# A change to a kernel

A Trainium2 kernel in Tile for eight cores. Each change is traced through the code before it is run; then its result is given, and at the end why.

## The inputs

From the reference program:

~~~python
D_MODEL = 1024
BATCH = 1
SEQ = 1024
DEPTH = 1
PLE_DIM = 256
GRID_W = 64
H_DIFF = 4
DH_DIFF = 64
DV_DIFF = 2 * DH_DIFF
H_NA = 8
DH_NA = 64
WIN_R = 8
WIN_C = 16
N_BUCKETS = 32
MAX_DIST = 128
Q_BLOCK = 128
W_A = H_DIFF * DV_DIFF
W_B = H_NA * DH_NA
D_MIX = W_A + W_B
SPLITS = (
    2 * H_DIFF * DH_DIFF,
    2 * H_DIFF * DH_DIFF,
    W_A,
    W_A,
    W_B,
    W_B,
    W_B,
    W_B,
)
D_IN = sum(SPLITS)
EPS = 1e-6
NEG = -1e30
kernel_name = "hybrid_diffattn_natten_encoder_layer"
_first_inputs = setup_float32
_narrow_inputs = setup_float32
~~~

The reference program's inputs, by name, type and shape, before any split over the cores:

~~~text
x: bfloat16 [1, 1024, 1024]
p: bfloat16 [1, 1, 1024, 256]
norm_g: bfloat16 [1, 1024]
w_in: bfloat16 [1, 1024, 4096]
w_out: bfloat16 [1, 1024, 1024]
q_norm_a: bfloat16 [1, 64]
k_norm_a: bfloat16 [1, 64]
lam_q1: bfloat16 [1, 64]
lam_k1: bfloat16 [1, 64]
lam_q2: bfloat16 [1, 64]
lam_k2: bfloat16 [1, 64]
subln_g: bfloat16 [1, 128]
t5_bias: bfloat16 [32, 4]
q_norm_b: bfloat16 [1, 64]
k_norm_b: bfloat16 [1, 64]
na_rpb: bfloat16 [1, 8, 15, 31]
w_ple_gate: bfloat16 [1, 1024, 1024]
w_ple_proj: bfloat16 [1, 256, 1024]
~~~

## The kernel

This version passes the check below.

~~~python
import ml_dtypes
import numpy as np
import concourse.bass as bass
import concourse.tile as tile
from concourse import mybir
from concourse.libnrt import PhysicalAddress, get_dma_mask_from_physical, logical_to_physical_core_id
from contextlib import ExitStack
F32 = mybir.dt.float32
BF16 = mybir.dt.bfloat16
F16 = mybir.dt.float16
ACT = mybir.ActivationFunctionType
ALU = mybir.AluOpType
GROUPS = [list(range(8))]
EPS = 1e-6
NEG = -1e30
BUCKET_STARTS = [
    (-1023, 15), (-90, 14), (-63, 13), (-45, 12), (-31, 11), (-22, 10), (-15, 9), (-11, 8),
    (-7, 7), (-6, 6), (-5, 5), (-4, 4), (-3, 3), (-2, 2), (-1, 1), (0, 0), (1, 17), (2, 18),
    (3, 19), (4, 20), (5, 21), (6, 22), (7, 23), (8, 24), (12, 25), (16, 26), (23, 27),
    (32, 28), (46, 29), (64, 30), (91, 31),
]
def input_shard_spec():
    return {
        "x": (None, ("core_a", "core_b", "hbm"), None),
        "p": (None, None, ("core_a", "core_b", "hbm"), None),
        "t5_bias": (None, ("core_a", "core_b")),
        "na_rpb": (None, ("core_a", "core_b", "hbm"), None, None),
    }
def _onehot():
    m = np.zeros((32, 2048), np.float32)
    rel = np.arange(2048) - 1024
    rel[0] = -1023
    bucket = np.zeros(2048, np.int64)
    for start, b in BUCKET_STARTS:
        bucket[rel >= start] = b
    m[bucket, np.arange(2048)] = 1.0
    return m
def _na_masks():
    col = np.zeros((128, 2, 40), np.float32)
    row = np.zeros((128, 12), np.float32)
    for ri in range(4):
        for ci in range(32):
            q = ri * 32 + ci
            for half, base in ((0, max(ci - 8, 0)), (1, min(ci, 24))):
                for cj in range(40):
                    if not base <= cj < base + 16:
                        col[q, half, cj] = NEG
            for j in range(12):
                if not 0 <= j - ri < 8:
                    row[q, j] = NEG
    return np.concatenate([col.reshape(128, 80), row], axis=1)
def kernel(tc, ins, outs):
    nc = tc.nc
    out = outs[0]
    x = ins["x"][0]
    w_in = ins["w_in"][0]
    w_out = ins["w_out"][0]
    w_gate = ins["w_ple_gate"][0]
    w_proj = ins["w_ple_proj"][0]
    p_in = ins["p"][0, 0]
    onehot_d = nc.inline_tensor(_onehot().astype(ml_dtypes.bfloat16), name="onehot")
    blk = np.kron(np.eye(2), np.ones((64, 64))).astype(np.float32)
    cst_d = nc.inline_tensor(np.concatenate([np.eye(128), blk, _na_masks()], axis=1).astype(ml_dtypes.bfloat16), name="cst_d")
    pid = nc.partition_id()
    head = pid // 2
    half = pid % 2
    LW = 1984
    l_dram = nc.dram_tensor("l_line", (128, LW), BF16)
    rpb_dram = nc.dram_tensor("rpb_line", (32, 560), BF16)
    with ExitStack() as es:
        cst = es.enter_context(tc.sbuf_pool(name="cst", bufs=1))
        wk = es.enter_context(tc.sbuf_pool(name="wk", bufs=2))
        ps = es.enter_context(tc.psum_pool(name="ps", bufs=2))
        nc.scalar.preload_act_table_set("natural_log_exp_and_others")
        def bank(shape, dt=F32, name="b"):
            return ps.tile(shape, dt, tag="b", bufs=4, name=name)
        def pair(shape, dt=F32, name="a"):
            return ps.tile(shape, dt, tag="a", bufs=2, name=name)
        wv = w_in.rearrange("(c p) n -> p c n", p=128)
        xr = cst.tile([128, 1024], BF16, name="xr")
        nc.sync.dma_start(out=xr[:], in_=x[:, :])
        consts = cst.tile([128, 348], BF16, name="consts")
        nc.scalar.dma_start(out=consts[:], in_=cst_d[:, :])
        g8 = cst.tile([8, 128], BF16, name="g8")
        nc.scalar.dma_start(out=g8[:], in_=ins["norm_g"][0].rearrange("(c p) -> c p", p=128))
        wB = cst.tile([128, 8, 256], BF16, name="wB")
        wA = cst.tile([128, 8, 512], BF16, name="wA")
        for dst, src in ((0, 2048), (64, 2560), (128, 3072), (192, 3584)):
            nc.sync.dma_start(out=wB[:, :, dst:dst + 64], in_=wv[:, :, bass.ds(pid * 64 + src, 64)])
        zrow = cst.tile([32, 64], BF16, name="zrow")
        nc.gpsimd.memset(zrow[:], 0.0)
        nc.scalar.dma_start(out=rpb_dram[:, 0:32], in_=zrow[:, 0:32])
        nc.scalar.dma_start(out=rpb_dram[:, 497:560], in_=zrow[:, 0:63])
        nc.scalar.dma_start(out=rpb_dram[:, 32:497], in_=ins["na_rpb"][0].rearrange("h a b -> h (a b)").to_broadcast([32, 465]))
        onehot_b = cst.tile([32, 2048], BF16, name="onehot_b")
        nc.sync.dma_start(out=onehot_b[:], in_=onehot_d[:, :])
        t5_t = cst.tile([32, 1], BF16, name="t5_t")
        nc.sync.dma_start(out=t5_t[:], in_=ins["t5_bias"][:, :])
        gvec = cst.tile([128, 4], BF16, name="gvec")
        for t, nm, lo in ((2, "q_norm_b", 0), (2, "k_norm_b", 64), (1, "k_norm_a", 0), (1, "k_norm_a", 64),
                          (0, "q_norm_a", 0), (0, "q_norm_a", 64)):
            nc.sync.dma_start(out=gvec[lo:lo + 64, t:t + 1], in_=ins[nm][0].rearrange("(p o) -> p o", o=1))
        t4 = cst.tile([128, 12, 48], BF16, name="t4")
        for ri in range(4):
            off = 32 + (3 - ri) * 31 + 15 - 8
            rb = rpb_dram[0:1, off:off + 1]
            nc.sync.dma_start(out=t4[32 * ri:32 * ri + 32], in_=bass.AP(rb.tensor, rb.offset, [[559, 32], [31, 12], [1, 48]]))
        KA, VA, QA, ZA = 0, 128, 256, 384
        for dst, src in ((KA, 512), (VA, 1024), (QA, 0), (ZA, 1536)):
            nc.sync.dma_start(out=wA[:, :, dst:dst + 128], in_=wv[:, :, bass.ds(head * 128 + src, 128)])
        gsub = cst.tile([128, 1], BF16, name="gsub")
        nc.sync.dma_start(out=gsub[:], in_=ins["subln_g"][0].rearrange("(p o) -> p o", o=1))
        lam_in = cst.tile([128, 4, 64], BF16, name="lam_in")
        for j, nm in enumerate(("lam_q1", "lam_k1", "lam_q2", "lam_k2")):
            nc.sync.dma_start(out=lam_in[:, j, :], in_=ins[nm][0:1, :].to_broadcast([128, 64]))
        ident = consts[:, 0:128]
        blk_b = consts[:, 128:256]
        masks = consts[:, 256:348]
        eps_t = cst.tile([128, 1], F32, name="eps_t")
        nc.vector.memset(eps_t[:], EPS)
        epss_t = cst.tile([128, 1], F32, name="epss_t")
        nc.vector.memset(epss_t[:], EPS * 2.0 ** -80)
        sh_t = cst.tile([128, 1], F32, name="sh_t")
        nc.vector.memset(sh_t[:], float(-40 * np.log(2.0)))
        one_t = cst.tile([128, 1], F32, name="one_t")
        nc.vector.memset(one_t[:], 1.0)
        zero_t = cst.tile([128, 1], F32, name="zero_t")
        nc.vector.memset(zero_t[:], 0.0)
        ones_b = cst.tile([128, 128], BF16, name="ones_b")
        nc.gpsimd.memset(ones_b[:], 1.0)
        qb = cst.tile([128, 1024], F16, name="qb")
        kb = cst.tile([128, 1024], F16, name="kb")
        k1 = cst.tile([128, 1024], F16, name="k1")
        k2 = cst.tile([128, 1024], F16, name="k2")
        nc.gpsimd.memset(qb[64:128, :], 0.0)
        nc.gpsimd.memset(kb[64:128, :], 0.0)
        nc.gpsimd.memset(k1[64:128, :], 0.0)
        nc.gpsimd.memset(k2[0:64, :], 0.0)
        prn = [[cst.tile([128, 360 if t in (0, 3) else 480], BF16, name="prn%d%d" % (t, c)) for c in range(2)] for t in range(4)]
        for c in range(2):
            nc.gpsimd.memset(prn[0][c][:, 320:360], 0.0)
            nc.gpsimd.memset(prn[1][c][:, 440:480], 0.0)
            nc.gpsimd.memset(prn[2][c][:, 440:480], 0.0)
            nc.gpsimd.memset(prn[3][c][:, 0:40], 0.0)
        identh = cst.tile([128, 128], F16, name="identh")
        nc.vector.tensor_copy(identh[:], ident)
        gps = bank([128, 8], BF16, name="gps")
        nc.tensor.transpose(gps[:], g8[:], ident[0:8, 0:8])
        gf = cst.tile([128, 8], F32, name="gf")
        nc.vector.tensor_copy(gf[:], gps[:])
        ss = cst.tile([128, 2], F32, name="ss")
        sqa = wk.tile([128, 512], BF16, tag="sqa", name="sqa")
        nc.scalar.activation(sqa[:], xr[:, 0:512], ACT.Square, bias=zero_t[:], accum_out=ss[:, 0:1])
        sqb = wk.tile([128, 512], BF16, tag="sqa", name="sqb")
        nc.vector.tensor_tensor_reduce(out=sqb[:], in0=xr[:, 512:1024], in1=xr[:, 512:1024], scale=1.0, scalar=0.0,
                                       op0=ALU.mult, op1=ALU.add, accum_out=ss[:, 1:2])
        sst = cst.tile([128, 1], F32, name="sst")
        nc.vector.tensor_tensor(sst[:], ss[:, 0:1], ss[:, 1:2], ALU.add)
        rstd = cst.tile([128, 1], F32, name="rstd")
        nc.scalar.activation(rstd[:], sst[:], ACT.Ln, bias=eps_t[:], scale=1.0 / 1024)
        nc.scalar.activation(rstd[:], rstd[:], ACT.Exp, bias=zero_t[:], scale=-0.5)
        xs = cst.tile([128, 1024], F16, name="xs")
        xTab = cst.tile([128, 2, 8, 4, 128], F16, tag="xT", name="xTab")
        xTa, xTb = xTab[:, 0], xTab[:, 1]
        xn = [cst.tile([128, 4, 128], F16, name="xn%d" % h) for h in range(2)]
        for h in range(2):
            if h:
                nc.scalar.activation(xs[:, 512:1024], xr[:, 512:1024], ACT.Copy, scale=rstd[:, 0:1])
            else:
                nc.vector.tensor_scalar(xs[:, 0:512], xr[:, 0:512], rstd[:, 0:1], None, ALU.mult)
        for h in range(2):
            pt = bank([128, 4, 128], F16, name="pt")
            for c in range(4):
                nc.tensor.transpose(pt[:, c, :], xs[:, 512 * h + 128 * c:512 * h + 128 * (c + 1)], identh[:])
            for c in range(4):
                if c % 2:
                    nc.scalar.activation(xn[h][:, c, :], pt[:, c, :], ACT.Copy, scale=gf[:, 4 * h + c:4 * h + c + 1])
                else:
                    nc.vector.tensor_scalar(xn[h][:, c, :], pt[:, c, :], gf[:, 4 * h + c:4 * h + c + 1], None, ALU.mult)
        with tc.collective(replica_groups=GROUPS, shared_outs=[xTa, xTb], sems=2) as cc:
            ia = cc.remote_dma_broadcast_einops(xTa.rearrange("p r c t -> p r (c t)"), xn[0][:].rearrange("p c t -> p (c t)"), remote_sem=cc.sems[0], repeat="R p f -> S p R f")
            ib = cc.remote_dma_broadcast_einops(xTb.rearrange("p r c t -> p r (c t)"), xn[1][:].rearrange("p c t -> p (c t)"), remote_sem=cc.sems[1], repeat="R p f -> S p R f")
            cc.wait_inc(cc.sems[0], ia, acquire=[xTa])
            cc.wait_inc(cc.sems[1], ib, acquire=[xTb])
        t5_b = cst.tile([32, 128], BF16, name="t5_b")
        nc.vector.tensor_copy(t5_b[:], t5_t[:].to_broadcast([32, 128]))
        lrow = cst.tile([128, 2048], BF16, tag="lrow", name="lrow")
        for j in range(4):
            lps = bank([128, 512], name="lps")
            nc.tensor.matmul(lps[:], lhsT=t5_b[:], rhs=onehot_b[:, 512 * j:512 * (j + 1)], start=True, stop=True)
            if j % 2:
                nc.scalar.copy(lrow[:, 512 * j:512 * (j + 1)], lps[:])
            else:
                nc.vector.tensor_copy(lrow[:, 512 * j:512 * (j + 1)], lps[:])
        nc.sync.dma_start(out=l_dram[:, :], in_=lrow[:, bass.ds(64 - 64 * half, LW)])
        strip = cst.tile([128, 1792], BF16, name="strip")
        for lo, off in ((0, 192), (64, 64 * LW + 64)):
            base = l_dram[0:1, 0:1]
            nc.sync.dma_start(out=strip[lo:lo + 64], in_=bass.AP(base.tensor, base.offset + off, [[LW - 1, 64], [1, 1792]]))
        wos = cst.tile([128, 1024], BF16, name="wos")
        nc.sync.dma_start(out=wos[:], in_=w_out[bass.ds(pid * 128, 128), :])
        wg = cst.tile([128, 8, 1024], BF16, tag="wg", name="wg")
        nc.sync.dma_start(out=wg[:], in_=w_gate.rearrange("(c p) n -> p c n", p=128))
        po = cst.tile([128, 256], BF16, name="po")
        nc.sync.dma_start(out=po[:], in_=p_in[:, :])
        wp = cst.tile([128, 2, 1024], BF16, name="wp")
        nc.sync.dma_start(out=wp[:], in_=w_proj.rearrange("(c p) n -> p c n", p=128))
        wo = cst.tile([128, 8, 1024], BF16, name="wo")
        nc.sync.dma_start(out=wo[:], in_=w_out.rearrange("(c p) n -> p c n", p=128))
        bias_na = cst.tile([128, 2, 2, 12, 40], BF16, name="bias_na")
        for c in range(2):
            o = 8 if c == 0 else 0
            nc.vector.tensor_tensor(bias_na[:, c, 0], t4[:, :, o:o + 40],
                                    masks[:, 40 * c:40 * c + 40].unsqueeze(1).to_broadcast([128, 12, 40]), ALU.add)
            nc.vector.tensor_tensor(bias_na[:, c, 1], bias_na[:, c, 0],
                                    masks[:, 80:92].unsqueeze(2).to_broadcast([128, 12, 40]), ALU.add)
        gs = cst.tile([128, 4], F32, name="gs")
        nc.vector.tensor_scalar(gs[:, 0:1], gvec[:, 0:1], 0.125, None, ALU.mult)
        nc.vector.tensor_copy(gs[:, 1:2], gvec[:, 1:2])
        nc.vector.tensor_scalar(gs[0:64, 2:3], gvec[0:64, 2:3], 0.125, None, ALU.mult)
        nc.vector.tensor_copy(gs[64:128, 2:3], gvec[64:128, 2:3])
        gqa8, gkaf, gqb8 = gs[:, 0:1], gs[:, 1:2], gs[:, 2:3]
        gsub8 = cst.tile([128, 1], F32, name="gsub8")
        def xTc(c):
            return (xTa if c < 4 else xTb), c % 4
        def xhalf(c, sh):
            t, cc_ = xTc(c)
            return t[:, 4 * sh:4 * sh + 4, cc_, :]
        def xown(c):
            t, cc_ = xTc(c)
            return t[:, :, cc_, bass.ds(half * 64, 64)]
        def acc(pp, w, col, rhs_of, cs):
            for c in cs:
                nc.tensor.matmul(pp, lhsT=w[:, c, col:col + 128], rhs=rhs_of(c), start=(c == 0), stop=(c == 7))
        def qknorm(pp, gv, writes):
            sq = wk.tile([128, 512], BF16, tag="sqn", name="sqn")
            nc.scalar.activation(sq[:], pp, ACT.Square, bias=zero_t[:])
            yield
            sp = bank([128, 512], name="sp")
            nc.tensor.matmul(sp[:], lhsT=blk_b, rhs=sq[:], start=True, stop=True)
            rs = wk.tile([128, 512], F32, tag="rsn", name="rsn")
            nc.scalar.activation(rs[:], sp[:], ACT.Ln, bias=eps_t[:], scale=1.0 / 64)
            nc.scalar.activation(rs[:], rs[:], ACT.Exp, bias=zero_t[:], scale=-0.5)
            for dst, lo, hi, *v in writes:
                f = v[0] if v else (lambda a: a)
                nc.vector.scalar_tensor_tensor(dst, f(pp[lo:hi]), gv[lo:hi], f(rs[lo:hi]), ALU.mult, ALU.mult)
            yield
        def silu(dst, pp, lo, hi, gv=None):
            zc = wk.tile([128, 512], F32, tag="zc", name="zc")
            nc.vector.tensor_scalar(zc[lo:hi], pp, -60.0, None, ALU.max)
            e = wk.tile([128, 512], F32, tag="se", name="se")
            nc.scalar.activation(e[lo:hi], zc[lo:hi], ACT.Exp, bias=zero_t[lo:hi], scale=-1.0)
            nc.scalar.activation(e[lo:hi], e[lo:hi], ACT.Ln, bias=one_t[lo:hi])
            nc.scalar.activation(e[lo:hi], e[lo:hi], ACT.Exp, bias=zero_t[lo:hi], scale=-1.0)
            if gv is None:
                nc.vector.tensor_tensor(dst, zc[lo:hi], e[lo:hi], ALU.mult)
            else:
                nc.vector.scalar_tensor_tensor(dst, zc[lo:hi], gv[lo:hi], e[lo:hi], ALU.mult, ALU.mult)
            yield
        vbT = cst.tile([64, 1024], BF16, name="vbT")
        zbs = cst.tile([64, 1024], BF16, name="zbs")
        va = cst.tile([128, 8, 128], BF16, name="va")
        qa = cst.tile([128, 512], F16, name="qa")
        zas = cst.tile([128, 512], F32, name="zas")
        def drain(*gens):
            gens = list(gens)
            while gens:
                for g in list(gens):
                    try:
                        next(g)
                    except StopIteration:
                        gens.remove(g)
        pq = pair([128, 2, 512], name="pq")
        pv_ = pair([128, 2, 512], name="pv_")
        for cs in (range(0, 4), range(4, 8)):
            for sh in range(2):
                acc(pq[:, sh, :], wB, 0, lambda c: xhalf(c, sh), cs)
            for sh in range(2):
                acc(pv_[:, sh, :], wB, 128, lambda c: xhalf(c, sh), cs)
        def bnorm(sh):
            def qwrite(c):
                dst = qb[0:64].rearrange("d (t c r w) -> d t c r w", t=4, c=2, r=4)[:, 2 * sh:2 * sh + 2, c]
                return (dst, 0, 64, lambda a: a.rearrange("d (t r c w) -> d t r c w", t=2, c=2, r=4)[:, :, :, c])
            yield from qknorm(pq[:, sh, :], gqb8, (qwrite(0), qwrite(1), (kb[0:64, 512 * sh:512 * (sh + 1)], 64, 128)))
        def bval():
            nc.vector.tensor_copy(vbT[:, :], pv_[0:64].rearrange("p a b -> p (a b)"))
            yield
            for sh in range(2):
                yield from silu(zbs[:, 512 * sh:512 * (sh + 1)], pv_[64:128, sh, :], 64, 128)
        def a_proj():
            for sh in range(2):
                pp = bank([128, 512], name="pp")
                acc(pp[:], wA, KA, lambda c: xhalf(c, sh), range(8))
                yield
                sl = slice(512 * sh, 512 * (sh + 1))
                yield from qknorm(pp, gkaf, ((k1[0:64, sl], 0, 64), (k2[64:128, sl], 64, 128)))
            pp = bank([128, 512], name="pp")
            acc(pp[:], wA, QA, xown, range(8))
            yield
            yield from qknorm(pp, gqa8, ((qa[:], 0, 128),))
            for sh in range(2):
                pv = bank([128, 4, 128], name="pv")
                for j in range(4):
                    for c in range(8):
                        t, cc_ = xTc(c)
                        nc.tensor.matmul(pv[:, j, :], lhsT=t[:, 4 * sh + j, cc_, :], rhs=wA[:, c, VA:VA + 128], start=(c == 0), stop=(c == 7))
                    if j == 1:
                        yield
                nc.vector.tensor_copy(va[:, 4 * sh:4 * sh + 4, :], pv[:])
                yield
            pp = bank([128, 512], name="pp")
            acc(pp[:], wA, ZA, xown, range(8))
            yield
            nc.vector.tensor_scalar(gsub8[:], gsub[:], 0.8, None, ALU.mult)
            yield from silu(zas[:], pp[:], 0, 128, gsub8)
        vbn = cst.tile([128, 8, 2, 64], BF16, name="vbn")
        vst = cst.tile([64, 8, 2, 120], BF16, name="vst")
        vg = vbT[:].rearrange("d (r c) -> d r c", c=64)
        CH = (0, 3, 6, 9, 4, 7, 10, 13)
        def bvals(ks):
            for k in ks:
                r = CH[k]
                for c in range(2):
                    nc.gpsimd.tensor_copy(vst[:, k, c].rearrange("d (r c) -> d r c", c=40), vg[:, r:r + 3, 24 * c:24 * c + 40])
            yield
            pvt = bank([128, 4, 2, 64], BF16, name="pvt")
            for j, k in enumerate(ks):
                for c in range(2):
                    nc.tensor.transpose(pvt[0:120, j, c, :], vst[:, k, c], ident[0:64, 0:64])
            nc.vector.tensor_copy(vbn[0:120, ks[0]:ks[0] + 4], pvt[0:120])
            yield
        yb = cst.tile([64, 1024], BF16, name="yb")
        kg = kb[:].rearrange("d (r c) -> d r c", c=64)
        ROWS = ((0, 8, 4, 0, (0, 1, 2), 0), (0, 11, 0, 1, (0, 1, 2, 3), 0),
                (4, 15, 0, 1, (4, 5, 6, 7), 0), (8, 16, 0, 0, (5, 6, 7), 40))
        def na(t):
            lo, hi, jr, kind, chunks, lead = ROWS[t]
            nr = hi - lo
            nk = nr * 40
            sp = pair([128, 2, 512], name="sna")
            l = wk.tile([128, 2], F32, tag="lna", name="lna")
            for c in range(2):
                nc.tensor.matmul(sp[:, c, 0:nk].rearrange("q (r c) -> q r c", c=40),
                                 lhsT=qb[:, 256 * t + 128 * c:256 * t + 128 * c + 128],
                                 rhs=kg[:, lo:hi, 24 * c:24 * c + 40], start=True, stop=True)
            yield
            for c in range(2):
                ns = wk.tile([128, 440], F32, tag="nsna", name="nsna")
                mx = wk.tile([128, 1], F32, tag="mxna", name="mxna")
                nc.vector.tensor_tensor_reduce(out=ns[:, 0:nk], in0=sp[:, c, 0:nk],
                                               in1=bias_na[:, c, kind, jr:jr + nr, :].rearrange("q r c -> q (r c)"),
                                               scale=-1.0, scalar=3e38, op0=ALU.add, op1=ALU.min, accum_out=mx[:])
                nc.scalar.activation(prn[t][c][:, lead:lead + nk], ns[:, 0:nk], ACT.Exp, bias=mx[:], scale=-1.0, accum_out=l[:, c:c + 1])
            yield
            rl = wk.tile([128, 2], F32, tag="rlna", name="rlna")
            nc.vector.reciprocal(rl[:], l[:])
            dg = wk.tile([128, 2, 128], BF16, tag="dgna", name="dgna")
            nc.vector.tensor_tensor(dg[:], ident.unsqueeze(1).to_broadcast([128, 2, 128]),
                                    rl[:].unsqueeze(2).to_broadcast([128, 2, 128]), ALU.mult)
            yield
            nch = len(chunks)
            pts = wk.tile([128, 2, 4, 128], BF16, tag="ptsna", name="ptsna")
            for c in range(2):
                ptp = bank([128, 4, 128], name="ptna")
                for j in range(nch):
                    nc.tensor.matmul(ptp[0:120, j, :], lhsT=prn[t][c][:, 120 * j:120 * j + 120], rhs=dg[:, c, :], start=True, stop=True)
                if c:
                    nc.scalar.copy(pts[0:120, c, 0:nch, :], ptp[0:120, 0:nch, :])
                else:
                    nc.vector.tensor_copy(pts[0:120, c, 0:nch, :], ptp[0:120, 0:nch, :])
            yield
            op = bank([64, 2, 128], name="ona")
            for c in range(2):
                for j, k in enumerate(chunks):
                    nc.tensor.matmul(op[:, c, :], lhsT=vbn[0:120, k, c, :], rhs=pts[0:120, c, j, :], start=(j == 0), stop=(j == nch - 1))
            for c in range(2):
                yv = yb[:].rearrange("d (r c) -> d r c", c=64)[:, 4 * t:4 * t + 4, 32 * c:32 * c + 32]
                zv = zbs[:].rearrange("d (r c) -> d r c", c=64)[:, 4 * t:4 * t + 4, 32 * c:32 * c + 32]
                nc.vector.tensor_tensor(yv, op[:, c].rearrange("d (r c) -> d r c", c=32), zv, ALU.mult)
            yield
        def chain(*gs_):
            for g in gs_:
                yield from g
        def lag(n, g):
            for _ in range(n):
                yield
            yield from g
        drain(bnorm(0), bnorm(1), chain(bval(), bvals((0, 1, 2, 3)), bvals((4, 5, 6, 7))),
              a_proj(), lag(4, chain(na(0), na(2))), lag(6, chain(na(1), na(3))))
        rb_ = cst.tile([64, 8, 128], BF16, name="rb_")
        with tc.collective(replica_groups=GROUPS, shared_outs=[rb_[:]], sems=1) as cc:
            i2 = cc.remote_dma_broadcast_einops(rb_[:], yb[:].rearrange("d (s f) -> d s f", s=8), remote_sem=cc.sems[0], rearrange="R p S f -> S p R f")
            cc.wait_inc(cc.sems[0], i2, acquire=[rb_[:]])
        rbc = cst.tile([128, 4, 128], BF16, name="rbc")
        rv = rb_[:].rearrange("d (h e) f -> d h e f", e=2)
        nc.sync.dma_start(out=rbc[0:64], in_=rv[:, :, 0])
        nc.sync.dma_start(out=rbc[64:128], in_=rv[:, :, 1])
        lp = cst.tile([128, 2], F32, name="lp")
        for j in range(2):
            scr = wk.tile([128, 64], F32, tag="lamscr", name="lamscr")
            nc.vector.tensor_tensor_reduce(out=scr[:], in0=lam_in[:, 2 * j, :], in1=lam_in[:, 2 * j + 1, :], scale=1.0, scalar=0.0,
                                           op0=ALU.mult, op1=ALU.add, accum_out=lp[:, j:j + 1])
        le = cst.tile([128, 2], F32, name="le")
        nc.scalar.activation(le[:], lp[:], ACT.Exp, bias=zero_t[:])
        neglam = cst.tile([128, 1], F32, name="neglam")
        nc.vector.tensor_sub(neglam[:], le[:, 1:2], le[:, 0:1])
        nc.vector.tensor_scalar(neglam[:], neglam[:], 0.2, None, ALU.subtract)
        nc.vector.tensor_scalar(neglam[:], neglam[:], 2.0 ** 96, -2.0 ** 96, ALU.min, ALU.max)
        ya = cst.tile([128, 512], BF16, name="ya")
        def diff(i):
            prs, dgs = [], []
            l = wk.tile([128, 2], F32, tag="ld", name="ld")
            for m, kk in enumerate((k1, k2)):
                sp = pair([128, 1024], name="sd")
                for j in range(2):
                    nc.tensor.matmul(sp[:, 512 * j:512 * (j + 1)], lhsT=qa[:, 128 * i:128 * (i + 1)], rhs=kk[:, 512 * j:512 * (j + 1)], start=True, stop=True)
                ns = wk.tile([128, 1024], F32, tag="nsd", name="nsd")
                mx = wk.tile([128, 1], F32, tag="mxd", name="mxd")
                nc.vector.tensor_tensor_reduce(out=ns[:], in0=sp[:], in1=strip[:, 768 - 256 * i:1792 - 256 * i],
                                               scale=-1.0, scalar=3e38, op0=ALU.add, op1=ALU.min, accum_out=mx[:])
                pr = wk.tile([128, 1024], BF16, tag="prd%d" % m, name="prd")
                nc.scalar.activation(pr[:], ns[:], ACT.Exp, bias=mx[:], scale=-1.0, accum_out=l[:, m:m + 1])
                prs.append(pr)
            yield
            rl = wk.tile([128, 2], F32, tag="rld", name="rld")
            nc.vector.reciprocal(rl[:], l[:])
            for m in range(2):
                dg = wk.tile([128, 128], BF16, tag="dgd%d" % m, name="dgd")
                if m:
                    nc.vector.tensor_scalar(dg[:], ident, rl[:, m:m + 1], neglam[:, 0:1], ALU.mult, ALU.mult)
                else:
                    nc.vector.tensor_scalar(dg[:], ident, rl[:, m:m + 1], None, ALU.mult)
                dgs.append(dg)
            at = wk.tile([128, 8, 128], BF16, tag="at", name="at")
            for g in range(2):
                ptp = bank([128, 4, 128], name="ptd")
                for j in range(4):
                    kc = 4 * g + j
                    for m in range(2):
                        nc.tensor.matmul(ptp[:, j, :], lhsT=prs[m][:, 128 * kc:128 * (kc + 1)], rhs=dgs[m][:], start=(m == 0), stop=(m == 1))
                nc.scalar.copy(at[:, 4 * g:4 * g + 4, :], ptp[:])
            yield
            o = bank([128, 128], name="o")
            for kc in range(8):
                nc.tensor.matmul(o[:], lhsT=va[:, kc, :], rhs=at[:, kc, :], start=(kc == 0), stop=(kc == 7))
            sl = slice(128 * i, 128 * (i + 1))
            sq = wk.tile([128, 128], BF16, tag="sqs", name="sqs")
            nc.scalar.activation(sq[:], o[:], ACT.Square, bias=zero_t[:], scale=2.0 ** -40)
            sp = bank([128, 128], name="sp")
            nc.tensor.matmul(sp[:], lhsT=ones_b[:], rhs=sq[:], start=True, stop=True)
            rs = wk.tile([128, 128], F32, tag="rss", name="rss")
            nc.scalar.activation(rs[:], sp[:], ACT.Ln, bias=epss_t[:], scale=1.0 / 128)
            zm = wk.tile([128, 128], F32, tag="zm", name="zm")
            nc.vector.scalar_tensor_tensor(zm[:], sp[:], 2.0 ** 48, zas[:, sl], ALU.is_lt, ALU.mult)
            nc.vector.tensor_tensor(zm[:], o[:], zm[:], ALU.mult)
            nc.scalar.activation(rs[:], rs[:], ACT.Exp, bias=sh_t[:], scale=-0.5)
            nc.vector.tensor_tensor(ya[:, sl], zm[:], rs[:], ALU.mult)
            yield
        woT = cst.tile([128, 8, 128], BF16, name="woT")
        xrT = cst.tile([128, 8, 128], BF16, name="xrT")
        pT = cst.tile([128, 2, 128], BF16, name="pT")
        wogs = cst.tile([128, 1024], BF16, name="wogs")
        wog = cst.tile([128, 8, 1024], BF16, tag="xT", name="wog")
        pjs = cst.tile([128, 1024], F32, tag="lrow", name="pjs")
        def transposed(dst, src, n):
            tp = bank([128, n, 128], BF16, name="tp")
            for c in range(n):
                nc.tensor.transpose(tp[:, c, :], src[:, 128 * c:128 * (c + 1)], ident)
            nc.vector.tensor_copy(dst[:], tp[:])
        def side():
            transposed(woT, wos, 8)
            yield
            for n in range(2):
                pw = bank([128, 512], name="pw")
                for c in range(8):
                    nc.tensor.matmul(pw[:], lhsT=woT[:, c, :], rhs=wg[:, c, 512 * n:512 * (n + 1)], start=(c == 0), stop=(c == 7))
                nc.vector.tensor_copy(wogs[:, 512 * n:512 * (n + 1)], pw[:])
                yield
            with tc.collective(replica_groups=GROUPS, shared_outs=[wog[:]], sems=1) as cc:
                inc = cc.remote_dma_broadcast_einops(wog[:], wogs[:], remote_sem=cc.sems[0], repeat="R p f -> S p R f")
                cc.wait_inc(cc.sems[0], inc, acquire=[wog[:]])
            transposed(xrT, xr, 8)
            transposed(pT, po, 2)
            yield
            for n in range(2):
                pj = bank([128, 512], name="pj")
                for c in range(2):
                    nc.tensor.matmul(pj[:], lhsT=pT[:, c, :], rhs=wp[:, c, 512 * n:512 * (n + 1)], start=(c == 0), stop=(c == 1))
                nc.vector.tensor_copy(pjs[:, 512 * n:512 * (n + 1)], pj[:])
                yield
        drain(diff(0), lag(1, diff(1)), side(), lag(2, diff(2)), lag(3, diff(3)))
        pg = pair([128, 2, 512], name="pg")
        pout = pair([128, 2, 512], name="pout")
        SL = (slice(0, 512), slice(512, 1024))
        for n in range(2):
            for c in range(8):
                nc.tensor.matmul(pg[:, n, :], lhsT=xrT[:, c, :], rhs=wg[:, c, SL[n]], start=(c == 0), stop=False)
        for n in range(2):
            for h in range(4):
                nc.tensor.matmul(pout[:, n, :], lhsT=rbc[:, h, :], rhs=wo[:, 4 + h, SL[n]], start=(h == 0), stop=False)
            for h in range(4):
                nc.tensor.matmul(pg[:, n, :], lhsT=rbc[:, h, :], rhs=wog[:, 4 + h, SL[n]], start=False, stop=False)
        ra = cst.tile([128, 8, 64], BF16, name="ra")
        with tc.collective(replica_groups=GROUPS, shared_outs=[ra[:]], sems=1) as cc:
            i1 = cc.remote_dma_broadcast_einops(ra[:], ya[:].rearrange("p (s f) -> p s f", s=8), remote_sem=cc.sems[0], rearrange="R p S f -> S p R f")
            cc.wait_inc(cc.sems[0], i1, acquire=[ra[:]])
        every_t = cst.tile([128, 2, 8, 512], BF16, tag="wg", name="every")
        every = [every_t[:, n] for n in range(2)]
        ots = [cst.tile([128, 512], BF16, name="ot%d" % n) for n in range(2)]
        for n in range(2):
            for h in range(4):
                nc.tensor.matmul(pg[:, n, :], lhsT=ra[:, 2 * h:2 * h + 2, :], rhs=wog[:, h, SL[n]], start=False, stop=(h == 3))
            for h in range(4):
                nc.tensor.matmul(pout[:, n, :], lhsT=ra[:, 2 * h:2 * h + 2, :], rhs=wo[:, h, SL[n]], start=False, stop=(h == 3))
            e = wk.tile([128, 512], F32, tag="se", name="se")
            nc.scalar.activation(e[:], pg[:, n, :], ACT.Sigmoid, bias=zero_t[:])
            x2 = wk.tile([128, 512], F32, tag="zc", name="x2")
            nc.vector.tensor_tensor(x2[:], pout[:, n, :], xr[:, SL[n]], ALU.add)
            nc.vector.tensor_tensor(e[:], e[:], pjs[:, SL[n]], ALU.mult)
            nc.vector.tensor_tensor(ots[n][:], e[:], x2[:], ALU.add)
        ov = out[0].rearrange("(r p) f -> p r f", r=8)
        with tc.collective(replica_groups=GROUPS, shared_outs=[every[0], every[1]], sems=2) as cc:
            for arm in tc.SwitchCoreId([mybir.EngineType.Pool, mybir.EngineType.SP], n=128):
                rank = arm.logical % 8
                src = arm.pa.phys
                dst = logical_to_physical_core_id(arm.logical - rank)
                pa = PhysicalAddress.from_phys(dst)
                mask = get_dma_mask_from_physical(src, dst)
                for n in range(2):
                    cc.remote_dma(every[n][:, rank, :], ots[n][:], remote_sem=cc.sems[n], pid=pa.pnc, routing_id=pa.rid, dma_engine_mask=mask)
                if rank == 0:
                    total = sum(bin(get_dma_mask_from_physical(logical_to_physical_core_id(arm.logical + r), src)).count("1") for r in range(8))
                    for n in range(2):
                        cc.wait_inc(cc.sems[n], total, acquire=[every[n]])
                    for n in range(2):
                        nc.sync.dma_start(out=ov[:, :, SL[n]], in_=every[n])
~~~

## The check

Each version is built for the chip and then run in the instruction-level simulator with its race detector on. The run must end, and the outputs must be finite and agree with the reference within bounds. A version can fail by a data race, a semaphore race, a deadlock, NaN or inf, wrong values, a read of memory that it has not written, or a refusal by the build. The simulator fills memory that was never written with NaN and refuses most reads of bytes that still belong to an earlier tile. Tile gives a tile its slot at its first write; tiles of one tag take their slots in the order in which the code first writes them, while other ready work may be reordered; a deadlock over slots is found when the kernel is built.

## Change 1, to the kernel above

~~~diff
--- before.py
+++ after.py
@@ -79,37 +79,41 @@
         wv = w_in.rearrange("(c p) n -> p c n", p=128)
         xr = cst.tile([128, 1024], BF16, name="xr")
         nc.sync.dma_start(out=xr[:], in_=x[:, :])
+        grow = cst.tile([128, 1024], BF16, name="grow")
+        nc.scalar.dma_start(out=grow[:], in_=ins["norm_g"][0:1, :].to_broadcast([128, 1024]))
         consts = cst.tile([128, 348], BF16, name="consts")
         nc.scalar.dma_start(out=consts[:], in_=cst_d[:, :])
-        g8 = cst.tile([8, 128], BF16, name="g8")
-        nc.scalar.dma_start(out=g8[:], in_=ins["norm_g"][0].rearrange("(c p) -> c p", p=128))
-        wB = cst.tile([128, 8, 256], BF16, name="wB")
-        wA = cst.tile([128, 8, 512], BF16, name="wA")
-        for dst, src in ((0, 2048), (64, 2560), (128, 3072), (192, 3584)):
-            nc.sync.dma_start(out=wB[:, :, dst:dst + 64], in_=wv[:, :, bass.ds(pid * 64 + src, 64)])
         zrow = cst.tile([32, 64], BF16, name="zrow")
         nc.gpsimd.memset(zrow[:], 0.0)
         nc.scalar.dma_start(out=rpb_dram[:, 0:32], in_=zrow[:, 0:32])
         nc.scalar.dma_start(out=rpb_dram[:, 497:560], in_=zrow[:, 0:63])
         nc.scalar.dma_start(out=rpb_dram[:, 32:497], in_=ins["na_rpb"][0].rearrange("h a b -> h (a b)").to_broadcast([32, 465]))
+        wB = cst.tile([128, 8, 256], BF16, name="wB")
+        wA = cst.tile([128, 8, 512], BF16, name="wA")
+        for dst, src in ((0, 2048), (64, 2560), (128, 3072), (192, 3584)):
+            nc.sync.dma_start(out=wB[:, :, dst:dst + 64], in_=wv[:, :, bass.ds(pid * 64 + src, 64)])
+        KA, VA, QA, ZA = 0, 128, 256, 384
+        def load_wA(dst, src):
+            nc.sync.dma_start(out=wA[:, :, dst:dst + 128], in_=wv[:, :, bass.ds(head * 128 + src, 128)])
+        load_wA(KA, 512)
         onehot_b = cst.tile([32, 2048], BF16, name="onehot_b")
-        nc.sync.dma_start(out=onehot_b[:], in_=onehot_d[:, :])
+        nc.gpsimd.dma_start(out=onehot_b[:], in_=onehot_d[:, :])
         t5_t = cst.tile([32, 1], BF16, name="t5_t")
-        nc.sync.dma_start(out=t5_t[:], in_=ins["t5_bias"][:, :])
+        nc.gpsimd.dma_start(out=t5_t[:], in_=ins["t5_bias"][:, :])
         gvec = cst.tile([128, 4], BF16, name="gvec")
         for t, nm, lo in ((2, "q_norm_b", 0), (2, "k_norm_b", 64), (1, "k_norm_a", 0), (1, "k_norm_a", 64),
                           (0, "q_norm_a", 0), (0, "q_norm_a", 64)):
-            nc.sync.dma_start(out=gvec[lo:lo + 64, t:t + 1], in_=ins[nm][0].rearrange("(p o) -> p o", o=1))
+            nc.gpsimd.dma_start(out=gvec[lo:lo + 64, t:t + 1], in_=ins[nm][0].rearrange("(p o) -> p o", o=1))
+        gsub = cst.tile([128, 1], BF16, name="gsub")
+        nc.sync.dma_start(out=gsub[:], in_=ins["subln_g"][0].rearrange("(p o) -> p o", o=1))
         t4 = cst.tile([128, 12, 48], BF16, name="t4")
         for ri in range(4):
             off = 32 + (3 - ri) * 31 + 15 - 8
             rb = rpb_dram[0:1, off:off + 1]
             nc.sync.dma_start(out=t4[32 * ri:32 * ri + 32], in_=bass.AP(rb.tensor, rb.offset, [[559, 32], [31, 12], [1, 48]]))
-        KA, VA, QA, ZA = 0, 128, 256, 384
-        for dst, src in ((KA, 512), (VA, 1024), (QA, 0), (ZA, 1536)):
-            nc.sync.dma_start(out=wA[:, :, dst:dst + 128], in_=wv[:, :, bass.ds(head * 128 + src, 128)])
-        gsub = cst.tile([128, 1], BF16, name="gsub")
-        nc.sync.dma_start(out=gsub[:], in_=ins["subln_g"][0].rearrange("(p o) -> p o", o=1))
+        load_wA(VA, 1024)
+        load_wA(QA, 0)
+        load_wA(ZA, 1536)
         lam_in = cst.tile([128, 4, 64], BF16, name="lam_in")
         for j, nm in enumerate(("lam_q1", "lam_k1", "lam_q2", "lam_k2")):
             nc.sync.dma_start(out=lam_in[:, j, :], in_=ins[nm][0:1, :].to_broadcast([128, 64]))
@@ -126,16 +130,16 @@
         nc.vector.memset(one_t[:], 1.0)
         zero_t = cst.tile([128, 1], F32, name="zero_t")
         nc.vector.memset(zero_t[:], 0.0)
-        ones_b = cst.tile([128, 128], BF16, name="ones_b")
-        nc.gpsimd.memset(ones_b[:], 1.0)
+        ones_b = cst.tile([128, 640], BF16, name="ones_b")
+        nc.vector.memset(ones_b[:], 1.0)
         qb = cst.tile([128, 1024], F16, name="qb")
         kb = cst.tile([128, 1024], F16, name="kb")
         k1 = cst.tile([128, 1024], F16, name="k1")
         k2 = cst.tile([128, 1024], F16, name="k2")
-        nc.gpsimd.memset(qb[64:128, :], 0.0)
-        nc.gpsimd.memset(kb[64:128, :], 0.0)
-        nc.gpsimd.memset(k1[64:128, :], 0.0)
-        nc.gpsimd.memset(k2[0:64, :], 0.0)
+        nc.vector.memset(qb[64:128, :], 0.0)
+        nc.vector.memset(kb[64:128, :], 0.0)
+        nc.vector.memset(k1[64:128, :], 0.0)
+        nc.vector.memset(k2[0:64, :], 0.0)
         prn = [[cst.tile([128, 360 if t in (0, 3) else 480], BF16, name="prn%d%d" % (t, c)) for c in range(2)] for t in range(4)]
         for c in range(2):
             nc.gpsimd.memset(prn[0][c][:, 320:360], 0.0)
@@ -144,39 +148,27 @@
             nc.gpsimd.memset(prn[3][c][:, 0:40], 0.0)
         identh = cst.tile([128, 128], F16, name="identh")
         nc.vector.tensor_copy(identh[:], ident)
-        gps = bank([128, 8], BF16, name="gps")
-        nc.tensor.transpose(gps[:], g8[:], ident[0:8, 0:8])
-        gf = cst.tile([128, 8], F32, name="gf")
-        nc.vector.tensor_copy(gf[:], gps[:])
-        ss = cst.tile([128, 2], F32, name="ss")
-        sqa = wk.tile([128, 512], BF16, tag="sqa", name="sqa")
-        nc.scalar.activation(sqa[:], xr[:, 0:512], ACT.Square, bias=zero_t[:], accum_out=ss[:, 0:1])
-        sqb = wk.tile([128, 512], BF16, tag="sqa", name="sqb")
-        nc.vector.tensor_tensor_reduce(out=sqb[:], in0=xr[:, 512:1024], in1=xr[:, 512:1024], scale=1.0, scalar=0.0,
-                                       op0=ALU.mult, op1=ALU.add, accum_out=ss[:, 1:2])
-        sst = cst.tile([128, 1], F32, name="sst")
-        nc.vector.tensor_tensor(sst[:], ss[:, 0:1], ss[:, 1:2], ALU.add)
-        rstd = cst.tile([128, 1], F32, name="rstd")
-        nc.scalar.activation(rstd[:], sst[:], ACT.Ln, bias=eps_t[:], scale=1.0 / 1024)
-        nc.scalar.activation(rstd[:], rstd[:], ACT.Exp, bias=zero_t[:], scale=-0.5)
-        xs = cst.tile([128, 1024], F16, name="xs")
         xTab = cst.tile([128, 2, 8, 4, 128], F16, tag="xT", name="xTab")
         xTa, xTb = xTab[:, 0], xTab[:, 1]
+        rstd = cst.tile([128, 1], F32, name="rstd")
+        sqx = wk.tile([128, 1024], BF16, tag="prd0", name="sqx")
+        nc.scalar.activation(sqx[:], xr[:], ACT.Square, bias=zero_t[:], accum_out=rstd[:])
+        xg = wk.tile([128, 1024], F32, tag="nsd", name="xg")
+        nc.vector.tensor_tensor(xg[:], xr[:], grow[:], ALU.mult)
+        nc.scalar.activation(rstd[:], rstd[:], ACT.Ln, bias=eps_t[:], scale=1.0 / 1024)
+        nc.scalar.activation(rstd[:], rstd[:], ACT.Exp, bias=zero_t[:], scale=-0.5)
+        xs = [cst.tile([128, 512], F16, name="xs%d" % h) for h in range(2)]
         xn = [cst.tile([128, 4, 128], F16, name="xn%d" % h) for h in range(2)]
-        for h in range(2):
-            if h:
-                nc.scalar.activation(xs[:, 512:1024], xr[:, 512:1024], ACT.Copy, scale=rstd[:, 0:1])
-            else:
-                nc.vector.tensor_scalar(xs[:, 0:512], xr[:, 0:512], rstd[:, 0:1], None, ALU.mult)
+        nc.vector.tensor_scalar(xs[0][:], xg[:, 0:512], rstd[:, 0:1], None, ALU.mult)
+        nc.scalar.activation(xs[1][:], xg[:, 512:1024], ACT.Copy, scale=rstd[:, 0:1])
         for h in range(2):
             pt = bank([128, 4, 128], F16, name="pt")
             for c in range(4):
-                nc.tensor.transpose(pt[:, c, :], xs[:, 512 * h + 128 * c:512 * h + 128 * (c + 1)], identh[:])
-            for c in range(4):
-                if c % 2:
-                    nc.scalar.activation(xn[h][:, c, :], pt[:, c, :], ACT.Copy, scale=gf[:, 4 * h + c:4 * h + c + 1])
-                else:
-                    nc.vector.tensor_scalar(xn[h][:, c, :], pt[:, c, :], gf[:, 4 * h + c:4 * h + c + 1], None, ALU.mult)
+                nc.tensor.transpose(pt[:, c, :], xs[h][:, 128 * c:128 * (c + 1)], identh[:])
+            if h:
+                nc.scalar.copy(xn[h][:], pt[:])
+            else:
+                nc.vector.tensor_copy(xn[h][:], pt[:])
         with tc.collective(replica_groups=GROUPS, shared_outs=[xTa, xTb], sems=2) as cc:
             ia = cc.remote_dma_broadcast_einops(xTa.rearrange("p r c t -> p r (c t)"), xn[0][:].rearrange("p c t -> p (c t)"), remote_sem=cc.sems[0], repeat="R p f -> S p R f")
             ib = cc.remote_dma_broadcast_einops(xTb.rearrange("p r c t -> p r (c t)"), xn[1][:].rearrange("p c t -> p (c t)"), remote_sem=cc.sems[1], repeat="R p f -> S p R f")
@@ -192,6 +184,9 @@
                 nc.scalar.copy(lrow[:, 512 * j:512 * (j + 1)], lps[:])
             else:
                 nc.vector.tensor_copy(lrow[:, 512 * j:512 * (j + 1)], lps[:])
+        warm = bank([128, 512], name="warm")
+        for _ in range(7):
+            nc.tensor.matmul(warm[:], lhsT=ones_b[:, 0:128], rhs=ones_b[:, 128:640], start=True, stop=True)
         nc.sync.dma_start(out=l_dram[:, :], in_=lrow[:, bass.ds(64 - 64 * half, LW)])
         strip = cst.tile([128, 1792], BF16, name="strip")
         for lo, off in ((0, 192), (64, 64 * LW + 64)):
@@ -250,12 +245,10 @@
             nc.vector.tensor_scalar(zc[lo:hi], pp, -60.0, None, ALU.max)
             e = wk.tile([128, 512], F32, tag="se", name="se")
             nc.scalar.activation(e[lo:hi], zc[lo:hi], ACT.Exp, bias=zero_t[lo:hi], scale=-1.0)
-            nc.scalar.activation(e[lo:hi], e[lo:hi], ACT.Ln, bias=one_t[lo:hi])
-            nc.scalar.activation(e[lo:hi], e[lo:hi], ACT.Exp, bias=zero_t[lo:hi], scale=-1.0)
-            if gv is None:
-                nc.vector.tensor_tensor(dst, zc[lo:hi], e[lo:hi], ALU.mult)
-            else:
-                nc.vector.scalar_tensor_tensor(dst, zc[lo:hi], gv[lo:hi], e[lo:hi], ALU.mult, ALU.mult)
+            nc.gpsimd.tensor_scalar(e[lo:hi], e[lo:hi], 1.0, -1.0, ALU.add, ALU.pow)
+            if gv is not None:
+                nc.gpsimd.tensor_scalar(e[lo:hi], e[lo:hi], gv[lo:hi], None, ALU.mult)
+            nc.gpsimd.tensor_tensor(dst, zc[lo:hi], e[lo:hi], ALU.mult)
             yield
         vbT = cst.tile([64, 1024], BF16, name="vbT")
         zbs = cst.tile([64, 1024], BF16, name="zbs")
@@ -283,8 +276,6 @@
                 return (dst, 0, 64, lambda a: a.rearrange("d (t r c w) -> d t r c w", t=2, c=2, r=4)[:, :, :, c])
             yield from qknorm(pq[:, sh, :], gqb8, (qwrite(0), qwrite(1), (kb[0:64, 512 * sh:512 * (sh + 1)], 64, 128)))
         def bval():
-            nc.vector.tensor_copy(vbT[:, :], pv_[0:64].rearrange("p a b -> p (a b)"))
-            yield
             for sh in range(2):
                 yield from silu(zbs[:, 512 * sh:512 * (sh + 1)], pv_[64:128, sh, :], 64, 128)
         def a_proj():
@@ -306,7 +297,7 @@
                         nc.tensor.matmul(pv[:, j, :], lhsT=t[:, 4 * sh + j, cc_, :], rhs=wA[:, c, VA:VA + 128], start=(c == 0), stop=(c == 7))
                     if j == 1:
                         yield
-                nc.vector.tensor_copy(va[:, 4 * sh:4 * sh + 4, :], pv[:])
+                nc.scalar.copy(va[:, 4 * sh:4 * sh + 4, :], pv[:])
                 yield
             pp = bank([128, 512], name="pp")
             acc(pp[:], wA, ZA, xown, range(8))
@@ -385,8 +376,11 @@
             for _ in range(n):
                 yield
             yield from g
-        drain(bnorm(0), bnorm(1), chain(bval(), bvals((0, 1, 2, 3)), bvals((4, 5, 6, 7))),
-              a_proj(), lag(4, chain(na(0), na(2))), lag(6, chain(na(1), na(3))))
+        drain(bnorm(0), bnorm(1))
+        nc.vector.tensor_copy(vbT[:, :], pv_[0:64].rearrange("p a b -> p (a b)"))
+        drain(chain(bvals((0, 1, 2, 3)), bvals((4, 5, 6, 7))), *[lag(i, na(i)) for i in range(4)],
+              lag(2, bval()))
+        drain(a_proj())
         rb_ = cst.tile([64, 8, 128], BF16, name="rb_")
         with tc.collective(replica_groups=GROUPS, shared_outs=[rb_[:]], sems=1) as cc:
             i2 = cc.remote_dma_broadcast_einops(rb_[:], yb[:].rearrange("d (s f) -> d s f", s=8), remote_sem=cc.sems[0], rearrange="R p S f -> S p R f")
@@ -447,7 +441,7 @@
             sq = wk.tile([128, 128], BF16, tag="sqs", name="sqs")
             nc.scalar.activation(sq[:], o[:], ACT.Square, bias=zero_t[:], scale=2.0 ** -40)
             sp = bank([128, 128], name="sp")
-            nc.tensor.matmul(sp[:], lhsT=ones_b[:], rhs=sq[:], start=True, stop=True)
+            nc.tensor.matmul(sp[:], lhsT=ones_b[:, 0:128], rhs=sq[:], start=True, stop=True)
             rs = wk.tile([128, 128], F32, tag="rss", name="rss")
             nc.scalar.activation(rs[:], sp[:], ACT.Ln, bias=epss_t[:], scale=1.0 / 128)
             zm = wk.tile([128, 128], F32, tag="zm", name="zm")
~~~

### Trace

1. The diff in order.
 - Loads: `grow` [128,1024] BF16 replaces `g8`; the wB, wA and gsub loads move; `onehot_b`, `t5_t` and `gvec` go to the gpsimd queue.
 - `ones_b` grows to 640 columns; it and the zero halves of qb, kb, k1, k2 are memset on vector.
 - Norm: `gps`, `gf`, `ss`, `sst` and tag `sqa` go; `sqx` (tag `prd0`), `xg` (tag `nsd`) and two `xs` tiles arrive; xn gets whole copies.
 - `warm`, a tag `b` bank, takes seven matmuls.
 - silu: its tail moves to gpsimd with `ALU.pow`.
 - The vbT copy leaves `bval`; the va copy goes to scalar.
 - Three drains replace one; `ones_b[:, 0:128]` is used in diff.

2. Loads. Does any reader precede its writer? `rpb_dram` is still written by three scalar DMAs (columns 0:32, 497:560, 32:497, which are all 560) before the four t4 reads are traced. wA still gets K at 0, V at 128, Q at 256 and Z at 384, so all 512 columns. `load_wA` uses `head`, defined above it. gvec columns 0, 1, 2 keep both halves. The three moved DMAs have equal dtypes on both sides and no transpose; the Trainium skill's DMA page allows plain copies from the Pool queue, and reserves transposes for SP and ACT. No reader loses its writer.

3. `grow`: `ins["norm_g"][0:1, :].to_broadcast([128, 1024])` has a repeated source and names each destination element once. The only remaining users of g in the norm are `xg` lines, so the removed `g8`, `gps` and `gf` leave no dangling name. `ident` still comes from consts for `identh`.

4. Norm arithmetic. `sqx` squares all 1024 columns with `accum_out=rstd[:]`; then Ln of rstd/1024 + eps and Exp at -0.5 give 1/rms. The old two half sums plus add gave the same total. `xg` = x·g in F32, `xs[0]` = xg[:, 0:512]·rstd, and `xs[1]` takes columns 512:1024. Transposes of `xs[h][:, 128c:128c+128]` fill `pt[:, c, :]` in F16, 1 KiB in one bank. xn therefore holds the same token-transposed x·g·rstd, with one F16 rounding fewer. Does the accumulator need a cleared start? The old `ss` columns also had no prior write, and rstd is used exactly as such an accumulator output. Values agree.

5. Borrowed tags. `prd0` holds [128,1024] BF16 for prd and for sqx; `nsd` holds [128,1024] F32 for both users. Both new tiles are first in their tags, and their last accesses (the Square, and the two xs scalings) depend only on early loads. They free long before diff(2) asks for a third.

6. Space. `grow` adds 2048 bytes and `ones_b` 1024; the two sqa slots return 2048, g8 256. Growth is under 1 KiB per partition, with a rough total near 190 KiB against about 208 KiB. It closes.

7. `warm`: lhsT `ones_b[:, 0:128]`, rhs `ones_b[:, 128:640]`, 512 fp32 columns, one bank. All 640 columns are memset first. Nothing reads the bank, and each matmul has `start=True`. Its release hangs on the seven matmuls only, so tag `b` moves on. On the memset hunk: qb, kb, k1 and k2 halves not memset are written by qknorm before any matmul reads 128 partitions.

8. Third-drain order, by rounds. The list is bvals chain, na(0..3) with lags 0 to 3, bval with lag 2.
 - Round 1: vst for chunks 0 to 3; na(0) scores.
 - Round 2: pvt, vbn[0:4]; na(0) softmax; na(1) scores.
 - Round 3: vst 4 to 7; silu writes zbs columns 0:512.
 - Round 4: vbn[4:8]; na(0) ptna; silu writes 512:1024.
 - Round 5: na(0) output reads vbn 0 to 2 and zbs columns 0:256.
 - Round 6: na(1), zbs 256:512; round 7: na(2), chunks 4 to 7, zbs 512:768; round 8: na(3).
 Could na read zbs before it is traced as written? Rounds 3 and 4 precede round 5, so no.

9. Tag `a`, two slots. pq is freed after both bnorms. pv_ is read by the vbT copy and by silu in rounds 3 and 4, yet sna1 is written in round 2. Is there a cycle? sna0 takes pq's slot. sna1 needs either sna0's slot, freed by na(0)'s two reductions in round 2, or pv_'s slot, freed by two `zc` reads that depend on nothing in na. na(0)'s reductions need bias_na and nsna only. sna2 (round 3) follows sna1's reads, listed earlier in that round. Even strict code order advances.

10. Other tags. lna is first written in stage 2 and last read in stage 3, so two are live at most. dgna and ptsna live one round past their stage. nsna and mxna take two per na, consumed in the same stage. Tag `b` after round 2: pvt, then ptna pairs and ona, each drained within its own or the following step; bval uses no bank. a_proj afterwards runs alone with pp plus sp. zc and se take three tiles in order; the third waits on sh0's gpsimd ops, which wait on nothing later. No slot cycle appears.

11. gpsimd silu. Operands: zc and e are SBUF F32, zbs and zas are SBUF, so the rule that GpSimd cannot touch PSUM holds; the PSUM read `pp` stays on vector. Values: zc ≥ -60 gives e ≤ about 1.1e26, 1+e finite, power -1 about 1e-26, finite. zc·that equals silu. For zas, e is first multiplied by gsub8 [128,1] F32, written on vector just before. Is `pow` accepted on Pool? The Trainium skill does not say; a two-op tensor_scalar with two immediates has the ordinary form.

12. For zbs, the gpsimd multiply reads partitions 64:128 and writes 0:64. The Trainium skill's GPSIMD page says each core works on its native 16 partitions and warns that a Pool instruction reading another core's preceding output needs a semaphore wait. Both inputs start at 64 and the output at 0, a whole-quadrant shift; the page states no ban on it. The e read-after-write is tracked by Tile, which generates the waits. A residual risk stays here, not a shown fault.

13. The scalar va copy moves PSUM F32 to SBUF BF16, legal for ScalarE. xT reuse by wog still follows a_proj's last reads, tracked as before.

14. Weighing: no ordering, slot or value fault was found. The riskiest access is `nc.gpsimd.tensor_tensor(dst, zc[lo:hi], e[lo:hi], ALU.mult)` with its partition shift, after `ALU.pow` on Pool; equal-start SBUF inputs close it as far as the lines show. The forecast is a pass, with a build refusal as the main alternative.

Verdict before the run: it passes the check (chance of passing: 78 in 100).

### Result

The version was refused by the build.

~~~text
AssertionError: tensor_scalar on nc.gpsimd: op0=add and op1=pow must each be one of bypass, add, subtract, mult, max, min, is_equal, is_gt, is_ge, is_le, is_lt, the Pool engine's TENSOR_SCALAR op set (neuron-cc: NCC_IXCG966 "Instruction engine check failed (Pool)"; a bit-vector op pair is a Vector-engine-only form there, NCC_IBIR766). not_equal and the bit-vector ops run on nc.vector.tensor_scalar; divide, pow, mod and abs_max on neither engine's tensor_scalar
~~~

## Trying a fix

The build refuses a `tensor_scalar` on `nc.gpsimd` whose op0 is add and op1 is pow. The only such line is the one the change put into `silu`: `nc.gpsimd.tensor_scalar(e[lo:hi], e[lo:hi], 1.0, -1.0, ALU.add, ALU.pow)`. It replaced the Ln and Exp pair that gave 1/(1+e). The message admits add but not pow on Pool, and says that pow and divide belong to neither engine's `tensor_scalar`, so moving the line to vector would not serve. A repair has to supply 1+e and its inverse with accepted operations. The add can stay on gpsimd; `nc.vector.reciprocal`, which `na` and `diff` already use on F32 SBUF tiles, inverts it. The later gpsimd lines use only mult, and no other printed line uses pow. All `silu` calls share the mended body.

~~~diff
--- before.py
+++ after.py
@@ -246,5 +246,6 @@
             e = wk.tile([128, 512], F32, tag="se", name="se")
             nc.scalar.activation(e[lo:hi], zc[lo:hi], ACT.Exp, bias=zero_t[lo:hi], scale=-1.0)
-            nc.gpsimd.tensor_scalar(e[lo:hi], e[lo:hi], 1.0, -1.0, ALU.add, ALU.pow)
+            nc.gpsimd.tensor_scalar(e[lo:hi], e[lo:hi], 1.0, None, ALU.add)
+            nc.vector.reciprocal(e[lo:hi], e[lo:hi])
             if gv is not None:
                 nc.gpsimd.tensor_scalar(e[lo:hi], e[lo:hi], gv[lo:hi], None, ALU.mult)
~~~

Add with a bypassed second operation is in the printed Pool set, and reciprocal takes the inverse without pow. With `zc` at least -60 the sum stays between 1 and about 1.1e26, so its inverse is finite. No tile or slot is added; the extra vector step waits only on the gpsimd add. The remaining risk is a fault hidden by the refusal, such as the Pool multiply from partitions 64:128 into 0:64, or a slot order in the split drains. Chance of passing: 85 in 100.

The patched version passed the check.

The run confirms that 1+e by an accepted Pool add, inverted by `nc.vector.reciprocal`, builds and agrees with the reference; the patched version was not run on a chip. The patch cures the fault for the check. It gives up an all-Pool tail: each `silu` call returns one step to the vector engine. The old Ln and Exp pair on scalar is another possible mend, which no run tested on this version.

## Why change 1 failed

The rule comes from the build's message: an engine's `tensor_scalar` takes only the ALU ops in that engine's own set, and each of its two ops must be in it. The kernel before the change kept clear of this, since its `silu` formed the inverse by `ACT.Ln` and `ACT.Exp` on scalar and no Pool line did arithmetic.

On a chip. The build refuses this version, so no program exists and nothing reaches a chip.

The trace in hindsight. Step 11 went wrong. It asked the right question, "Is `pow` accepted on Pool?", and then closed it with "a two-op tensor_scalar with two immediates has the ordinary form". The form of the instruction says nothing about which ALU ops an engine takes, so the lack of a known rule was treated as permission.

The printed code offered a warning. The passing kernel never uses `ALU.pow`; its inverses come from `ACT.Ln` with `ACT.Exp` or from `nc.vector.reciprocal`. Its Pool compute lines were all `memset` or `tensor_copy`. The exact op set appears only in the message.

Step 14 then ranked the partition shift of `nc.gpsimd.tensor_tensor(dst, zc[lo:hi], e[lo:hi], ALU.mult)` as the riskiest access. The patched version keeps that line and passes, so step 12's residual risk was not the fault. The value arithmetic in step 11, the rounds in step 8 and the growth under 1 KiB in step 6 recount correctly.

Two smaller slips had no effect on the result. Step 8 calls its drain the third, but it is the second; the third is `drain(a_proj())`. Step 5 says that diff(2) asks for a third tile, but with `xg` first in tag `nsd` the third is already the second `ns` of diff(0), and with `sqx` first in tag `prd0` the third is the `pr` of diff(1). Both still come after the borrowed tiles' last accesses.

To carry over. When a change moves arithmetic to another engine, check each ALU op of each moved instruction against that engine's op set for that instruction. A legal memory space and a familiar operand form do not make an op such as `pow` available.
